# A change to a kernel

A Trainium2 kernel in raw Bass. Each change is traced through the code before it is run; then its result is given, and at the end why.

## The inputs

From the reference program:

~~~python
D_MODEL = 2048
BATCH = 1
SEQ = 256
DEPTH = 2
N_HEADS_MLA = 8
QK_NOPE_DIM = 128
QK_ROPE_DIM = 64
V_HEAD_DIM = 128
Q_LORA_RANK = 512
KV_LORA_RANK = 256
D_MLA = N_HEADS_MLA * V_HEAD_DIM
ROPE_THETA = 10000.0
Q_BLOCK = 128
POOL_WINDOWS = (2, 4, 8, 16)
N_POOL_GROUPS = 4
POOL_GROUP_DIM = 128
D_POOL = N_POOL_GROUPS * POOL_GROUP_DIM
N_CONV_HEADS = 4
CONV_HEAD_DIM = 128
D_CONV = N_CONV_HEADS * CONV_HEAD_DIM
CONV_WIDTH = 3
D_MIX = D_MLA + D_POOL + D_CONV
SPLIT_SIZES = (Q_LORA_RANK, KV_LORA_RANK, QK_ROPE_DIM, D_MLA, D_POOL, D_POOL, D_CONV, D_CONV, D_CONV, D_CONV)
D_IN_PROJ = sum(SPLIT_SIZES)
LN_EPS = 1e-5
RMS_EPS = 1e-6
DEEPNORM_ALPHA = (2 * DEPTH) ** 0.25
DEEPNORM_BETA = (8 * DEPTH) ** -0.25
DEPTH_2 = 1
HEAD_DIM = D_MODEL // 16
FOX_HEADS = 6
SWA_HEADS = 6
SWA_KV_HEADS = 2
MEM_HEADS = 4
MEM_LEN = 256
WINDOW = 128
D_FF = 5632
EPS = 1e-6
NEG_INF = -1e30
FOX_W = FOX_HEADS * HEAD_DIM
SWA_Q_W = SWA_HEADS * HEAD_DIM
MEM_W = MEM_HEADS * HEAD_DIM
def setup_inputs(seed=0):
    out = dict(first_inputs(seed))
    for name, value in second_inputs(seed + 1).items():
        if name != "x":
            out[name + "_2"] = value
    return out
def setup_inputs(seed=0):
    import zlib
    import numpy as np
    out = dict(_drawn_inputs(seed))
    spreads = {}
    factors = {'emb_ln_g': 4.604,
     'emb_ln_b': 4.037,
     'q_norm_g': 8.0,
     'kv_norm_g': 8.0,
     'pool_scale': 3.94,
     'b_out': 18.048,
     'ln_g': 3.582,
     'ln_b': 2.944,
     'ffn1_norm_2': 6.46,
     'mix_norm_2': 6.278,
     'mem_norm_2': 8.0,
     'fox_q_gain_2': 8.0,
     'fox_k_gain_2': 8.0,
     'swa_q_gain_2': 8.0,
     'swa_k_gain_2': 8.0,
     'swa_sinks_2': 31.352,
     'mem_q_gain_2': 8.0,
     'mem_k_gain_2': 8.0,
     'ffn2_norm_2': 7.394}
    for name, (base, spread) in spreads.items():
        noise = np.random.default_rng([zlib.crc32(name.encode()), seed]).standard_normal(out[name].shape)
        drawn = base * np.exp(spread * noise) if base else spread * noise
        out[name] = __import__('jax').numpy.asarray(drawn.astype(out[name].dtype))
    for name, factor in factors.items():
        out[name] = (out[name] * factor).astype(out[name].dtype)
    return out
~~~

## The kernel

This version passes the check below. Parts that the changes do not touch are left out, as marked.

~~~python
from contextlib import ExitStack
import numpy as np
import concourse.bass as bass
from concourse import mybir
F32 = mybir.dt.float32
F32R = mybir.dt.float32r
I32 = mybir.dt.int32
ALU = mybir.AluOpType
ACT = mybir.ActivationFunctionType
AX = mybir.AxisListType
P = 128
D = 2048
S = 256
KT = D // P
TB = S // P
DEPTH = 2
# ... lines 17 to 20 left out
GROUPS = 4
WINDOWS = (2, 4, 8, 16)
FOX, SWA, SWA_KV, MEM = 6, 6, 2, 4
# ... lines 24 to 27 left out
CT = FT // CHUNKS
HALF = CT // 2
# ... lines 30 to 35 stand in the diff
MLA_SCALE = (128 + ROPE) ** -0.5
HEAD_SCALE = 128 ** -0.5
# ... lines 38 to 49 left out
for _name, _width in (
        ("emb_g", KT), ("emb_b", KT), ("ffn1_g", KT), ("mix_g", KT), ("mem_g", KT), ("ffn2_g", KT),
        ("ln_g", DEPTH * KT), ("ln_b", DEPTH * KT), ("b_out", DEPTH * KT),
        ("q_g", DEPTH * KQ), ("kv_g", DEPTH * KKV), ("pool_s", DEPTH * GROUPS), ("conv", DEPTH * 3 * GROUPS),
        ("fox_q", 1), ("fox_k", 1), ("swa_q", 1), ("swa_k", 1), ("mem_q", 1), ("mem_k", 1),
        ("forget", FOX), ("sinks", SWA), ("inv_freq", 1), ("rope_sign", 1), ("count", max(WINDOWS)),
# ... lines 56 to 58 left out
class Region:
    def __init__(self, name, slabs, pieces, tiles, groups):
        self.name, self.n, self.pieces, self.tiles, self.groups = name, slabs, pieces, tiles, groups
        self.blocks = sum(pieces)
def plan():
    regions = []
    for layer in range(DEPTH):
        regions += [
            Region(f"in_a{layer}", 16, (8, 8), 16, 2), Region(f"uq{layer}", 4, (4, 8), 12, 3),
# ... lines 68 to 74 stand in the diff
            regions += [Region("nat0", 4, (8, 8), TB, 2), Region("heads", 24, (8, 8), 6 * TB, 2),
                        Region("nat1", 4, (8, 8), TB, 2), Region("mixout", KT, (8, 8), KT, 2)]
        for c in range(CHUNKS):
            tail = TAIL_TILES if c == CHUNKS - 1 else 0
            regions += [Region(f"up{part}{c}", 2 * CT, (8, 8), 2 * CT, 2),
                        Region(f"wide{part}{c}", WIDE * (KT - tail) // WIDE_TILES, (8, 8), 0, 2)]
            if tail:
                regions.append(Region(f"down{part}{c}", 2 * tail, (6, 5), tail, 2))
    s = t = g = pairs = lows = units = ups = wides = convs = start = 0
    used = {}
    for r in regions:
        r.s0, r.t0, r.g0 = s, t, g
# ... lines 87 to 89 left out
        r.up, r.wide, r.conv = r.name[:2] == "up", r.name[:4] == "wide", r.name[:4] == "conv"
# ... lines 91 to 93 left out
        r.kind = next((k for n, k in (("up", "unit"), ("wide", "unit"), ("conv", "unit"), ("down", "down"), ("uq", "uq"), ("uk", "uk"), ("uv", "uv"),
                                      ("pool", "pool"), ("mem", "natural"), ("nat", "natural"), ("heads", "natural"),
                                      ("out", "natural"))
                       if r.name.startswith(n)), "tile")
        r.layer = int(r.name[-1]) if r.name[-1].isdigit() else 0
# ... lines 99 to 110 left out
        r.span = WIDE if r.wide else 4
        r.unit0, r.up0, r.wide0, r.conv0 = units, ups, wides, convs
# ... lines 113 to 124 left out
REG = {r.name: r for r in REGIONS}
# ... lines 126 to 166 left out
MIX_ORDER = [(2, 0, 1, 3)] * DEPTH + [(0, 1, 2, 3)]
def layer_steps(layer):
# ... lines 169 to 175 stand in the diff
    if layer == 0:
        put(7, "tables")
# ... lines 178 to 189 left out
    put(13, "silu", layer, 0, 4)
    put(24, "silu", layer, 4, 8)
    for h, slot in enumerate((24, 26, 28, 30, 34, 36, 38, 40)):
        head_steps(put, layer * HEADS + h, slot, slot + 4)
# ... lines 194 to 210 stand in the diff
    put(47 + 8, "moments", ln, 1)
    put(47 + 12, "moments", ln, 2)
# ... lines 213 to 218 left out
def mix_steps():
    steps = {}
    def put(slot, *step):
        where = (("nat0", slot) if slot < 4 else ("heads", slot - 4) if slot < 28 else ("nat1", slot - 28)
# ... lines 223 to 232 stand in the diff
        put(slot, "mix_split", DEPTH, c)
    for c in range(len(PAIRS) // 2):
# ... lines 235 to 238 left out
def ffn_steps():
# ... lines 240 to 248 left out
    def put(r, slot, *step):
        if slot >= r.n:
            r, slot = REGIONS[REGIONS.index(r) + 1], slot - r.n
        steps.setdefault((r.name, slot), []).append(step)
    for r in REGIONS:
        for e in range(r.n // WIDE if r.wide else 0):
# ... lines 255 to 260 left out
            if r.name == "wide11" and not last:
                put(r, end + 5, "wide_square", e)
                put(r, end + 6, "wide_fold", e)
                for n in range(WIDE_TILES):
                    put(r, end + 5 + n // 2, "gain", "mix", WIDE_TILES * e + n)
# ... lines 266 to 268 left out
    for kt in range(8, KT):
        put(*((REG["down11"], 6) if kt < 10 else (REG["nat0"], int(kt >= 14))), "gain", "mix", kt)
    put(REG["nat0"], 1, "wide_fold", 3)
    return steps
TURNED_OVER = {("mixout", 2)}
# ... lines 274 to 279 stand in the diff
STEPS = {}
for _l in range(DEPTH):
    STEPS.update(layer_steps(_l))
# ... lines 283 to 285 left out
STEPS[("nat0", 2)] = [("factor", "mix"), ("factor_sum", "mix")]
STEPS.setdefault(("nat0", 3), []).append(("memory_key",))
STEPS = in_order(STEPS)
def build(nc, t):
    with ExitStack() as ctx:
# ... lines 291 to 303 left out
        x_tok = at("x_tok", [P, TB, D], F32, x_at)
        memk = at("memk", [P, MEM, S], F32)
        conv_nat = at("conv_nat", [P, TB, 2 * S], F32, cursor[0] - 4 * S * MEM)
# ... lines 307 to 309 left out
        KB = 1024
# ... lines 311 to 326 left out
        branch = at("branch", [P, 4, S], F32, work + 32 * KB)
# ... lines 328 to 331 left out
        mix = at("mix", [P, KT, S], F32, work + 46 * KB)
        feat = at("feat", [P, 24, S], F32, work)
        v_nat = at("v_nat", [P, TB, (FOX + SWA_KV) * P], F32, work + 24 * KB)
        decay = at("decay", [P, FOX, S], F32, work + 32 * KB)
# ... lines 336 to 372 left out
        cum = at("cum", [P, TB, FOX], F32)
# ... lines 374 to 380 left out
        acc = [bank(f"acc{i}", [P, 2 * S]) for i in range(2)]
# ... lines 382 to 384 left out
        sums = bank("sums", [P, 2 * S])
# ... lines 386 to 394 left out
        stored = sem("stored")
# ... lines 396 to 420 left out
        conv_out, conv_silu, conv_gated, conv_turned = (sem(n) for n in ("conv_out", "conv_silu", "conv_gated", "conv_turned"))
# ... lines 422 to 428 left out
        gated = sem("gated")
# ... lines 430 to 442 left out
        mix_final, mix_h, mix_l = sem("mix_final"), sem("mix_h"), sem("mix_l")
# ... lines 444 to 452 left out
        def walk(eng, slot, between, chain=None):
            for name in ORDER:
                r = REG[name]
                between(name)
                if r.looped:
                    first, span, runs = r.loop
# ... lines 459 to 475 left out
        def last_of_unit(r, k):
            return r.kind == "unit" and k % r.span == r.span - 1
# ... lines 478 to 483 left out
        def halves_till(r, k, i):
            return val(r.unit0 + k // r.span + 1, 1, i)
        def ups_till(r, k, i):
            return val(r.up0 + k // 4, 1, i)
# ... lines 488 to 494 stand in the diff
            pairs = hidden[:, :, :].rearrange("p (u m) s -> p u m s", m=2)
            return pairs[:, val(k // 4 - 1, 1, i), :, :]
# ... lines 497 to 538 left out
        def chunk_there(eng, ln, c, b):
            eng.wait_ge(stored, REG["out" + ln[2:]].t0 + TB * c + b + 1)
# ... lines 541 to 549 left out
        def wait_added(eng, r, kt):
# ... lines 551 to 553 left out
            else:
                eng.wait_ge(stored, r.t0 + kt - tail + 1)
        def mix_split(name):
            return {"out0": 0, "out1": 1}.get(name)
        def tiles_done(r, k, i):
            T = r.t0
# ... lines 560 to 600 left out
        def tile_dest(r, tile):
            if r.name[:4] == "in_a":
                return lat[:, tile, :] if tile < 7 else mix[:, 12 if tile == 15 else tile - 7, :]
            if r.kind == "uq":
                return q[:, tile, :]
            if r.kind == "uk":
# ... lines 607 to 614 stand in the diff
            if n < MLA_ALL:
                h = n % HEADS
# ... lines 617 to 641 left out
        def pool_bank(r, g):
            return (sums, acc[(r.t0 + 1) % 2])[g // 2][:, S * (g % 2):S * (g % 2) + S]
# ... lines 644 to 650 stand in the diff
            return r.kind in ("uq", "uk", "uv")
        def acc_of(r, T):
            if four_banks(r):
                return (acc[0][:, :], acc[1][:, :], flat(score[0][:, :, :]), flat(score[1][:, :, :]))[T % 4]
# ... lines 655 to 661 stand in the diff
            return (prod, up)[T % 2][:, :] if four_banks(r) and T % 4 >= 2 else lowsum[:, T % 2, :]
        def gate_stored(layer, tile):
            if tile < 8:
                return REG[f"in_a{layer}"].t0 + 7 + tile + 1
            if tile < 12:
# ... lines 667 to 673 stand in the diff
            cut = AT["upto"][0]
            for n in range(2 * TB):
                b, w = n // 2, slice(n % 2 * D // 2, (n % 2 + 1) * D // 2)
                eng.dma_start(x_tok[:, b, w], t["x"][:, b, w]).then_inc(x_in[n], 16)
            eng.dma_start(par[:, 0:cut], t["par"][:, 0:cut]).then_inc(par_in, 16)
            def slot(r, k, i):
# ... lines 680 to 691 left out
                if r.name[:4] == "in_b" and k == 1:
                    eng.wait_ge(stored, REG[f"uk{r.layer}"].t0)
# ... lines 694 to 696 left out
                if r.name[:4] == "in_a" and k == 12:
                    eng.wait_ge(stored, r.t0 + 7)
# ... lines 699 to 704 left out
                if r.name[:3] == "out" and k == 8:
                    eng.wait_ge(stored, r.t0 + TB)
# ... lines 707 to 725 left out
        def _(eng):
# ... lines 727 to 738 left out
            def middle_of(r, k):
                if r.name[:4] == "in_a":
                    return 12
# ... lines 742 to 748 stand in the diff
                middle = middle_of(r, k)
                halfway = [x for x in steps if (r.kind in ("tile", "natural") or r.conv) and (
                    r.kind != "natural" and x[0] in ("turn", "mixv", "lat_sum") or x not in SCORES_FIRST and x[0] in ("memory_feature", "scores", "forget_turn", "cum", "decay")
# ... lines 752 to 759 left out
                def bank_free(tile, per):
# ... lines 761 to 763 left out
                    elif r.name == "in_a1" and tile < TB:
                        eng.wait_ge(stored, REG["mem0"].t0 + TB)
                    elif four_banks(r):
                        eng.wait_ge(stored, max(r.t0 + tile - 3, REG[f"in_a{r.layer}"].t0 + 15 + (r.t0 + tile) % 2))
                    elif r.name[:4] == "in_b" and tile < 2:
                        eng.wait_ge(stored, r.t0 + tile - 3)
                    elif r.name[:4] == "in_d" and tile == 0:
# ... lines 771 to 780 stand in the diff
                        eng.wait_ge(shifted, TB * (MLA_ALL + FOX0 + FOX))
                    elif r.name == "mixout" and tile < 4:
                        eng.wait_ge(stored, r.t0)
                    elif r.t0 + tile >= 2:
                        eng.wait_ge(stored, val(r.t0 + tile - 1, per, i))
                    return bank_of(r, tile) if r.kind == "natural" else acc_of(r, r.t0 + tile)
# ... lines 787 to 898 left out
                elif r.kind == "pool":
                    piece_ready(0)
                    piece_ready(1)
                    for g in range(GROUPS):
                        a = pool_bank(r, g)
                        if g == 2:
                            eng.wait_ge(stored, r.t0)
                        eng.wait_ge(pool_ready, GROUPS * r.layer + g + 1)
# ... lines 907 to 920 left out
                else:
                    q_ = k % r.per
                    for piece in range(2):
# ... lines 924 to 928 left out
                        for b in range(TB):
                            tile = TB * (k // r.per) + b
                            a = bank_free(tile, 0) if q_ == 0 and piece == 0 else bank_of(r, tile)
                            for c in range(2 * piece, 2 * piece + 2):
# ... lines 933 to 935 left out
                                if b == 0 and r.name == "nat0":
                                    wait_split(eng, "mix", kt)
# ... lines 938 to 948 left out
            def unit_bank_free(r, u, i):
                if r.name == "up10" and i is None and u == 0:
                    eng.wait_ge(stored, REG["mem1"].t0 + TB)
# ... lines 952 to 955 left out
                else:
                    eng.wait_ge(stored, val(r.t0 + 4 * (u - 1), 4, i))
            def conv_bank_free(r, u, b):
                if u == 0:
                    eng.wait_ge(stored, REG[f"in_d{r.layer}"].t0)
# ... lines 961 to 967 stand in the diff
                elif kind == "lat_sum":
                    eng.wait_ge(lat_folded, a[0] + 1)
                    eng.matmul(sums[:, 0:S], ones, lat_sq[:, 0, :], start=True, stop=True)
                    eng.matmul(sums[:, S:2 * S], ones, lat_sq[:, KQ, :], start=True, stop=True).then_inc(lat_sums, 1)
# ... lines 972 to 990 left out
                elif kind == "forget":
                    for kt in (KT - 2, KT - 1):
                        wait_split(eng, "mix", kt)
                    eng.wait_ge(variance, N_OF["mix"] + 1)
# ... lines 995 to 1016 left out
                elif kind == "decay":
                    pair = a[0]
                    eng.wait_ge(cum_done, 1)
                    if pair:
                        eng.wait_ge(decay_done, pair)
# ... lines 1022 to 1025 left out
                elif kind == "scores":
# ... lines 1027 to 1030 left out
                    if what == "mla":
                        layer = n // HEADS
                        eng.wait_ge(stored, REG[f"in_b{layer}"].t0)
                        eng.wait_ge(roped, 2 * layer + 2)
                    else:
                        eng.wait_ge(stored, REG["heads"].t0)
# ... lines 1037 to 1052 left out
                elif kind == "mixv":
# ... lines 1054 to 1058 left out
                    if what == "fox" and h >= 2:
                        eng.wait_ge(stored, REG["mixout"].t0)
# ... lines 1061 to 1093 left out
        def _(eng):
            def split_high(piece, r, k, i):
# ... lines 1096 to 1102 left out
                to = column_of(r, piece)
                eng.activation(high[:, s % SPLIT, to:to + n * P],
                               raw[:, s % RAW, at_:at_ + n * P], ACT.Copy).then_inc((highs_a, highs_b)[piece], 1)
            def slot(r, k, i):
# ... lines 1107 to 1121 left out
                done = tiles_done(r, k, i)
                early = early_of(r, done, nxt)
                for nth, (tile, per, prod_, pper) in enumerate(done + [(None,) * 4]):
# ... lines 1125 to 1131 left out
                    T = r.t0 + tile
# ... lines 1133 to 1140 left out
                    if four_banks(r):
                        eng.wait_ge(stored, max(T - 3, REG[f"in_a{r.layer}"].t0 + 15 + T % 2))
                    elif T >= 2:
                        eng.wait_ge(stored, val(T - 1, per, i))
# ... lines 1145 to 1150 left out
            def unit_gates(r, k, i):
                eng.wait_ge(unit_scaled, int(r.name[2]))
                eng.wait_ge(stored, val(r.t0 + k, 4, i))
# ... lines 1154 to 1173 left out
            def conv_copies(r, k, i):
                n = r.conv0 + k // r.span
                if n:
                    eng.wait_ge(conv_gated, n)
                for b in range(TB):
                    if b == 0:
                        eng.wait_ge(unit_half, halves_till(r, k, i))
# ... lines 1181 to 1188 stand in the diff
                T, b = r.t0 + tile, tile % TB
                if r.kind == "natural" and b == 0:
# ... lines 1191 to 1223 left out
            def layer_norm(name, fill):
# ... lines 1225 to 1248 left out
                for j in range(KT // 2):
# ... lines 1250 to 1260 left out
                    from_ = [turn_banks[j % 4][:, m * S:(m + 1) * S] for m in range(2)]
# ... lines 1262 to 1306 left out
            def do(kind, *a):
# ... lines 1308 to 1316 left out
                elif kind == "memory":
                    for n in range(*a):
                        src, to, gain, there = memory_tile(n)
                        eng.wait_ge(there, 16)
                        eng.activation(to[:, 0:S], src, ACT.Copy, scale=gain).then_inc(mem_h, 1)
# ... lines 1322 to 1331 left out
                elif kind == "memory_heads":
                    b = a[0]
                    eng.wait_ge(stored, REG["mem1"].t0 + 2 * TB)
# ... lines 1335 to 1349 left out
                elif kind == "gain":
                    name, kt = a
                    gain, source = GAIN_OF[name]
                    if name == "mix":
                        wait_added(eng, REG[source], kt)
                    else:
                        eng.wait_ge(stored, REG[source].t0 + kt + 1)
# ... lines 1357 to 1365 left out
                elif kind == "lat_square":
                    eng.wait_ge(stored, REG[f"in_a{a[0]}"].t0 + KQ + KKV)
                    eng.wait_ge(residual_done, a[0] + 1)
                    eng.activation(lat_sq[:, :, :], lat[:, 0:KQ + KKV, :], ACT.Square).then_inc(lat_sq_done, 1)
# ... lines 1370 to 1375 stand in the diff
                    eng.activation(mix[:, lo:hi, :], mix[:, lo:hi, :], ACT.Silu).then_inc(gated, 1)
                elif kind == "normed":
# ... lines 1378 to 1380 left out
                    for b in range(TB):
                        eng.wait_ge(stored, REG["heads"].t0 + TB * c + b + 1)
# ... lines 1383 to 1388 left out
                elif kind == "feature":
                    c, half = a
                    pair, gain = pair_of(2 * c + half)
                    eng.wait_ge(head_turned, 2 * c + half + 1)
                    eng.activation(flat(pair), sums[:, :], ACT.Copy, scale=p_(gain)).then_inc(pair_done, 1)
# ... lines 1394 to 1421 left out
                elif kind == "mix_split":
                    layer, c = a
                    at_ = MIX_ORDER[layer].index(c)
# ... lines 1425 to 1427 left out
                    elif c == 2:
                        eng.wait_ge(stored, REG[f"in_d{layer}"].t0)
                        eng.wait_ge(scores_done, HEADS * (layer + 1))
                        eng.wait_ge(products, REG[f"in_d{layer}"].g0)
                    elif c == 3:
                        eng.wait_ge(mix_final, layer + 1)
                    else:
                        eng.wait_ge(head_out, HEADS * (layer + 1))
                    eng.activation(mixs[:, 4 * c:4 * c + 4, 0:S], mix[:, 4 * c:4 * c + 4, :], ACT.Copy).then_inc(mix_h, 1)
# ... lines 1437 to 1443 stand in the diff
                if name == "in_a0":
                    layer_norm("emb", None)
# ... lines 1446 to 1449 left out
            def step_(ins):
                nonlocal steps_done
                ins.then_inc(pool_order, 1)
                steps_done += 1
                eng.wait_ge(pool_order, steps_done)
# ... lines 1455 to 1471 left out
        def _(eng):
# ... lines 1473 to 1481 left out
            def slot(r, k, i):
# ... lines 1483 to 1495 left out
                done = tiles_done(r, k, i)
# ... lines 1497 to 1507 left out
            def unit_products(r, k, i):
                for b in range(TB):
                    eng.wait_ge(silu_done, val(2 * r.up0 + k // 2 + b + 1, 2, i))
                    eng.scalar_tensor_tensor(out=unit_prod[:, b, :], in0=unit_bank(r, k, b)[:, S:2 * S],
                                             scalar=unit_stat[:, 2, b:b + 1], in1=unit_silu[:, b, :],
                                             op0=ALU.mult, op1=ALU.mult).then_inc(stored, 2)
            def hidden_turn(r, k, i):
                part = k % 4
                if part == 0:
                    eng.wait_ge(stored, val(r.t0 + k, 4, i))
                from_ = unit_prod[:, :, :].rearrange("p b (m j f) -> p j b m f", m=2, f=QUAD)
                to = unit_turn[:, :, :].rearrange("p m (b q s) -> p q b m s", b=TB, s=QUAD)
# ... lines 1520 to 1524 left out
            def hidden_low(r, k, i):
                eng.wait_ge(unit_high, ups_till(r, k, i))
                pair = hidden_pair(r, k, i)
                eng.tensor_tensor(pair[:, :, S:2 * S], unit_turn[:, :, :], pair[:, :, 0:S].bitcast(F32), ALU.subtract)\
                    .then_inc(hidden_done, 2)
            def store(r, k, i, tile, per):
                T = r.t0 + tile
                first, second = acc_of(r, T)[:, 0:S], lowsum_of(r, T)
# ... lines 1533 to 1543 left out
                def done(ins, and_wait=False):
                    ins.then_inc(stored, 1 + (r.spare if tile == r.tiles - 1 else 0))
                    if and_wait:
# ... lines 1547 to 1553 stand in the diff
                        done(eng.tensor_tensor(stage[:, b, :], bank_of(r, tile), stage[:, b, :], ALU.add))
                        return
                    if r.name == "mem1":
                        done(eng.scalar_tensor_tensor(out=memv[:, b, :], in0=acc[T % 2][:, :], scalar=mem_inv[:, 8 + b:9 + b],
# ... lines 1558 to 1560 left out
                    to, from_ = natural_dest(r, tile)[:, S:2 * S], bank_of(r, tile)[:, S:2 * S]
                    if r.name[:3] == "nat" or r.name == "heads":
                        done(eng.tensor_scalar(to, from_, token[:, 2, b:b + 1], None, ALU.mult))
                    elif r.name == "mem0" and tile < TB:
                        done(eng.tensor_scalar(to, from_, mem_inv[:, 8 + b:9 + b], None, ALU.mult))
                    else:
                        done(eng.tensor_copy(to, from_))
                elif r.kind == "down":
                    xt = x[:, KT - TAIL_TILES + tile, :]
                    step_(eng.scalar_tensor_tensor(out=xt, in0=first, scalar=0.5, in1=xt, op0=ALU.mult, op1=ALU.add))
                    if final_tile:
                        done(eng.scalar_tensor_tensor(out=xt, in0=acc_of(r, T)[:, S:2 * S], scalar=0.5, in1=xt,
                                                      op0=ALU.mult, op1=ALU.add))
                        return
                    done(eng.tensor_tensor(xt, xt, second, ALU.add))
                elif r.name == "mixout":
                    xt = x[:, tile, :]
                    step_(eng.tensor_tensor(xt, first, xt, ALU.add))
                    done(eng.tensor_tensor(xt, xt, second, ALU.add), True)
                    add_squares("ffn2", moment, moment_sq[:, :], xt, tile == KT - 1)
                elif r.kind == "pool":
                    eng.wait_ge(gated, gates_done(r.layer, 8 + tile))
                    ins = eng.scalar_tensor_tensor(out=mix[:, 8 + tile, :], in0=pool_bank(r, tile),
# ... lines 1584 to 1594 stand in the diff
                    eng.wait_ge(moments_in, SQUARE_NORMS.index(name) + 1)
                else:
# ... lines 1597 to 1600 left out
            def variance_of(name):
# ... lines 1602 to 1633 left out
                to = token if name == "mix" else unit_stat
                eng.tensor_scalar(to[:, 0, :], sums[:, 0:TB], 1.0 / D, RMS_EPS, ALU.mult, ALU.add).then_inc(variance, 1)
# ... lines 1636 to 1640 left out
            def rotate(a, b, c, s_, out, out_b, count):
# ... lines 1642 to 1644 left out
                eng.wait_ge(roped, count)
            def do(kind, *a):
# ... lines 1647 to 1651 left out
                elif kind == "memory":
                    for n in range(*a):
                        src, to, gain, _ = memory_tile(n)
# ... lines 1655 to 1688 left out
                elif kind == "residual":
                    layer, c = a
                    w = slice(512 * c, 512 * (c + 1))
                    for b in range(TB):
                        ins = eng.scalar_tensor_tensor(out=x_tok[:, b, w], in0=z[:, b, w], scalar=ALPHA, in1=rows[:, 0, w],
                                                       op0=ALU.mult, op1=ALU.mult)
                    step_(ins)
                    for b in range(TB):
                        ins = eng.tensor_tensor(x_tok[:, b, w], x_tok[:, b, w], rows[:, 1, w], ALU.add)
# ... lines 1698 to 1712 left out
                elif kind == "wide_move":
                    w, first, end = a
                    eng.wait_ge(wide_out, 2 * w + 2)
                    from_ = wide_nat[:, :, :].rearrange("p b (m j f) -> p j b m f", m=WIDE_TILES, f=QUAD)
                    to = wide_turn[:, :, :].rearrange("p m (b q s) -> p q b m s", b=TB, s=QUAD)
# ... lines 1718 to 1727 left out
                elif kind == "wide_fold":
# ... lines 1729 to 1733 left out
                    ins = eng.tensor_tensor(late_moment[:, S:2 * S], late_moment[:, S:2 * S], sq[:, 0, :], ALU.add)
# ... lines 1735 to 1768 left out
                elif kind == "rope_k":
# ... lines 1770 to 1774 left out
                    for half in range(2):
                        a = slice(ROPE * half, ROPE * half + ROPE)
                        ins = eng.tensor_tensor(kr[a, half, :], lat[a, 6, :], lat[a, 7, :], ALU.add)
# ... lines 1778 to 1784 left out
                elif kind == "conv_gate":
                    layer, g = a
                    n = REG[f"conv{layer}"].conv0 + g
                    eng.wait_ge(conv_silu, n)
                    eng.tensor_tensor(conv_prod[:, :, P:S], conv_nat[:, :, P:2 * P], conv_nat[:, :, 2 * P:3 * P], ALU.mult)
                    eng.tensor_tensor(conv_prod[:, :, 0:P], conv_nat[:, :, 0:P], conv_nat[:, :, 3 * P:4 * P], ALU.mult)\
                        .then_inc(conv_gated, 1)
                    eng.wait_ge(conv_gated, n)
# ... lines 1793 to 1799 stand in the diff
                    if half:
                        ins.then_inc(conv_turned, 1)
                elif kind == "conv":
                    layer, g = a
# ... lines 1804 to 1830 stand in the diff
                    src = branch[:, 3, :]
                    eng.wait_ge(stored, REG[f"in_b{layer}"].t0 + 2 * g + 1)
# ... lines 1833 to 1842 left out
                    step_(eng.tensor_tensor(y[:, 0:w], cur[:, 0:w], p_("count", 0, w), ALU.mult))
# ... lines 1844 to 1847 left out
                    eng.wait_ge(pool_ready, GROUPS * layer + g + 1)
# ... lines 1849 to 1859 left out
                elif kind == "forget":
# ... lines 1861 to 1863 left out
                    eng.tensor_tensor(up[both, :], sums[both, 0:S], prod[both, :], ALU.add).then_inc(logit_rows, 1)
# ... lines 1865 to 1876 left out
                elif kind == "cum":
                    eng.wait_ge(cum_sum, 1)
                    eng.tensor_copy(cum[:, :, :], sums[:, 0:8 * TB].rearrange("p (b h) -> p b h", b=TB)[:, :, 0:FOX])
                    eng.tensor_copy(cum_rows[0:FOX, :], sums[0:FOX, S:2 * S]).then_inc(cum_done, 1)
                elif kind == "decay":
                    pair = a[0]
                    eng.wait_ge(decay_sum, pair + 1)
                    eng.tensor_copy(flat(decay[:, 2 * pair:2 * pair + 2, :]), sums[:, :]).then_inc(decay_done, 1)
# ... lines 1885 to 1888 left out
                elif kind == "mix_split":
                    layer, c = a
                    eng.wait_ge(mix_h, 4 * layer + MIX_ORDER[layer].index(c) + 1)
# ... lines 1892 to 1894 left out
                elif kind == "mixv":
# ... lines 1896 to 1898 left out
                    if what == "mla":
                        eng.wait_ge(gated, gates_done(n // HEADS, dest))
                        eng.tensor_tensor(mix[:, dest, :], head_ps[n % 2][:, 0:S], mix[:, dest, :], ALU.mult)\
                            .then_inc(head_out, 1)
                    else:
                        eng.tensor_copy(mix[:, dest, :], head_ps[n % 2][:, 0:S]).then_inc(head_out, 1)
            def shifted_scores(n):
# ... lines 1906 to 1912 left out
                if what == "fox":
                    eng.wait_ge(decay_done, FOX // 2)
                    for b in range(TB):
                        w = keys_seen(what, b)
                        ins = eng.scalar_tensor_tensor(out=pr[:, b, 0:w], in0=sc[:, b, 0:w], scalar=cum[:, b, h:h + 1],
# ... lines 1918 to 1920 left out
                for b in range(TB):
                    w = keys_seen(what, b)
                    to, from_ = pr[:, b, 0:w], sc[:, b, 0:w]
                    if what == "mla":
                        ins = eng.scalar_tensor_tensor(out=to, in0=from_, scalar=MLA_SCALE, in1=causal[:, b, 0:w],
# ... lines 1926 to 1928 left out
                    elif what == "fox":
                        ins = eng.tensor_tensor(to, to, causal[:, b, 0:w], ALU.add)
                    else:
                        ins = eng.scalar_tensor_tensor(out=to, in0=dist[:, b, 0:w], scalar=-slope, in1=from_,
# ... lines 1933 to 2035 left out
            def between(name):
# ... lines 2037 to 2039 left out
                if name == "in_b0":
# ... lines 2041 to 2045 left out
                    step_(eng.tensor_copy(wfs[:, :, 0:FOX], wf_in_k))
                    eng.tensor_tensor(wfs[:, :, FOX:2 * FOX], wf_in_k, wfs[:, :, 0:FOX].bitcast(F32),
# ... lines 2048 to 2054 stand in the diff
                if name in ("wide11", "mixout"):
                    step_(eng.memset((late_moment if name == "wide11" else moment)[:, :], 0.0))
            walk(eng, slot, between, chain)
# ... lines 2058 to 2062 left out
        self.eng, self.sem, self.n, self.i, self.per = eng, sem, 0, None, 0
# ... lines 2064 to 2072 left out
def _tiles(w, columns=None):
    w = w if columns is None else w[:, columns]
    k, n = w.shape
    return np.ascontiguousarray(w.reshape(k // P, P, n // P, P).transpose(2, 1, 0, 3)).reshape(n // P, P, k)
def _rows(w, per, width):
    k, n = w.shape
    a = w.reshape(k // P // per, per, P, n // width, width).transpose(3, 0, 2, 1, 4)
    return np.ascontiguousarray(a).reshape(-1, P, per * width)
def _cols(v):
    return np.asarray(v).reshape(-1, P).T
def _all(v):
    return np.broadcast_to(np.asarray(v).reshape(1, -1), (P, np.size(v)))
def layout(inp):
# ... lines 2086 to 2090 left out
    half = ROPE // 2
    first = [arange(QLAT + KVLAT), starts["kr"] + arange(P) % ROPE, starts["g"] + arange(1024)]
# ... lines 2093 to 2101 stand in the diff
    uq = [_tiles(a["w_uq"][l], np.concatenate([nope] + rope)) for l in range(DEPTH)]
    out["w_uq"] = np.concatenate([u.reshape(4, 3, P, QLAT).transpose(0, 2, 1, 3).reshape(4, P, 3 * QLAT) for u in uq])
    kcols = (arange(HEADS)[:, None] * 2 * P + arange(P)).ravel()
    out["w_uk"] = np.stack([_tiles(a["w_ukv"][l], kcols).transpose(1, 0, 2).reshape(P, -1) for l in range(DEPTH)])
    out["w_uv"] = np.concatenate([_rows(a["w_ukv"][l][:, kcols + P], KKV, 512) for l in range(DEPTH)])
    out["w_pool"] = np.ascontiguousarray(a["w_pool"].transpose(0, 2, 1, 3)).reshape(DEPTH, P, GROUPS * P)
    chunks = [a["w_out"][l].reshape(4, 512, D)[list(MIX_ORDER[l])].reshape(D, D) for l in range(DEPTH)]
    out["w_out"] = np.concatenate([_rows(w, 4, 512) for w in chunks])
    rows = [(a["emb_ln_g"], a["emb_ln_b"], a["b_out"][0]), (a["ln_g"][0], a["ln_b"][0], a["b_out"][1])]
    out["rows"] = np.ascontiguousarray(np.broadcast_to(np.asarray(rows)[:, None], (DEPTH, P, 3, D)))
    for part in ("1", "2"):
        gate_up = [a[f"ffn{part}_{n}_2"][0] for n in ("gate", "up")]
        slabs = np.stack([_tiles(w) for w in gate_up], 1).reshape(2 * FT, P, D)
# ... lines 2115 to 2154 left out
    values = dict(
# ... lines 2156 to 2164 left out
        count=_all(1 / np.arange(1, max(WINDOWS) + 1, dtype=np.float32)),
# ... lines 2166 to 2180 left out
~~~

## The check

Each version is built for the chip and then run in the instruction-level simulator with its race detector on. The run must end, and the outputs must be finite and agree with the reference within bounds. A version can fail by a data race, a semaphore race, a deadlock, NaN or inf, wrong values, a read of memory that it has not written, or a refusal by the build. The simulator fills memory that was never written with NaN and refuses most reads of bytes that still belong to an earlier tile. The race detector takes semaphore waits and drains, with what follows from them, as order. Queue order serves between TensorE's matmuls and transposes, except in the row-tile case below; on another engine it does not order a compute instruction's write after an earlier compute instruction's read, whatever the distance. It also counts as data races, when nothing orders them, two engines on one PSUM bank and 32-partition quadrant, reads included; two matmuls from different row tiles of one tiling mode into one bank and quadrant; and two Pool instructions in which different Q7 cores both read or both write the same 16 partitions, the cores being counted from each operand's start partition. A wait on an engine's compute instruction covers its earlier compute instructions. Most reads of SBUF or PSUM bytes last written under another tensor's name are refused, padding included.

## Change 1, to the kernel above

~~~diff
--- before.py
+++ after.py
@@ -30,6 +30,7 @@
 QUAD = 32
 WIDE = 6
 WIDE_TILES = 4
+CONV_UNITS = 2
 TAIL_TILES = 4
 LN_EPS, RMS_EPS = 1e-5, 1e-6
 ALPHA = (2 * DEPTH) ** 0.25
@@ -68,7 +69,8 @@
             Region(f"uk{layer}", 1, (8, 8), 8, 8), Region(f"uv{layer}", 2, (4, 4), 2 * TB, 2),
             Region(f"in_b{layer}", 8, (8, 8), 8, 2),
             Region(f"in_c{layer}", 2, (8, 8), 2, 2), Region(f"pool{layer}", 1, (2, 2), 4, 4),
-            Region(f"in_d{layer}", 1, (8, 8), 1, 2), Region(f"conv{layer}", 4 * (GROUPS - 1), (8, 8), 0, 2),
+            Region(f"in_d{layer}", 1, (8, 8), 1, 2), Region(f"conv{layer}", 4 * CONV_UNITS, (8, 8), 0, 2),
+            Region(f"in_e{layer}", 4, (8, 8), 4, 2),
             Region(f"out{layer}", KT, (8, 8), 4 * TB, 2), Region(f"mem{layer}", 4, (8, 8), 2 * TB, 2)]
     for part in (1, 2):
         if part == 2:
@@ -169,7 +171,7 @@
     steps = {}
     def put(slot, *step):
         for name, first in (("in_a", 0), ("uq", 16), ("uk", 20), ("uv", 21), ("in_b", 23), ("in_c", 31),
-                            ("pool", 33), ("in_d", 34), ("conv", 35), ("out", 47)):
+                            ("pool", 33), ("in_d", 34), ("conv", 35), ("in_e", 43), ("out", 47)):
             r = REG[f"{name}{layer}"]
             if first <= slot < first + r.n:
                 steps.setdefault((r.name, slot - first), []).append(step)
@@ -194,17 +196,16 @@
     for g in range(GROUPS):
         put(24 + 2 * g if g < 3 else 31, "pool", layer, g)
         put(25 + 2 * g, "silu", layer, 8 + g, 9 + g)
-        if g:
+        if 1 <= g <= CONV_UNITS:
             put(35 + 4 * g, "conv_gate", layer, g)
             put(35 + 4 * g, "conv_move", layer, g, 0)
             put(36 + 4 * g, "conv_move", layer, g, 1)
             put(37 + 4 * g, "conv", layer, g)
         else:
-            put(33, "silu", layer, 12, 13)
-            put(34, "conv", layer, 0)
+            put(33 + 4 * g, "silu", layer, 12 + g, 13 + g)
+            put(34 + 4 * g, "conv", layer, g)
     for slot, c in zip((44, 45), MIX_ORDER[layer]):
         put(slot, "mix_split", layer, c)
-    put(49, "mix_split", layer, MIX_ORDER[layer][3])
     ln = f"ln{layer}"
     put(47 + 4, "shift", ln)
     put(47 + 5, "moments", ln, 0)
@@ -223,10 +224,10 @@
                  if slot < 32 else ("mixout", slot - 32))
         steps.setdefault(where, []).append(step)
     put(3, "forget")
-    put(3, "forget_turn")
-    put(4, "cum")
+    put(4, "forget_turn")
+    put(5, "cum")
     for pair in range(FOX // 2):
-        put(5 + pair, "decay", pair)
+        put(6 + pair, "decay", pair)
     for n, slot in enumerate((10, 11, 12, 13, 14, 15, 18, 19, 20, 21, 22, 23, 26, 27, 30, 30)):
         head_steps(put, MLA_ALL + n, slot, slot + 3 if n < FOX0 + 2 else 32)
     for slot, c in ((25, 0), (29, 1), (31, 2), (32, 3)):
@@ -274,6 +275,7 @@
 for _l in range(DEPTH):
     TURNED_OVER |= {(f"in_a{_l}", 2), (f"in_a{_l}", 10)}
     TURNED_OVER |= {(f"in_b{_l}", k) for k in (0, 2, 4, 6)}
+    TURNED_OVER |= {(f"in_e{_l}", 2)}
 def in_order(steps):
     rank = {"mixv": 0, "turn": 1, "silu": 2, "exps": 2, "shift": 2, "factor": 2, "forget": 2, "square": 3, "headnorm": 3, "scores": 5}
     return {k: sorted(v, key=lambda x: rank.get(x[0], 4)) for k, v in steps.items()}
@@ -488,7 +490,7 @@
         def unit_bank(r, k, b):
             if r.conv:
                 a, c = (acc[(r.t0 + n) % 2][:, :] for n in range(2))
-                return ((a, sums[:, :]), (c, a), (sums[:, :], c))[k // r.span][b]
+                return ((a, sums[:, :]), (c, a))[k // r.span][b]
             n = r.unit_in_part + k // r.span + int(r.name[-2])
             return acc[b][:, :] if n % 2 else flat(score[b][:, :, :])
         def hidden_pair(r, k, i):
@@ -607,8 +609,8 @@
                 return kn[:, tile, :]
             if r.name[:4] == "in_b":
                 return branch[:, 3, :] if tile % 2 == 0 else mix[:, 8 + tile // 2, :]
-            if r.name[:4] in ("in_c", "in_d"):
-                g, e = divmod(tile + (1 if r.name[:4] == "in_c" else 3), 4)
+            if r.name[:4] in ("in_c", "in_d", "in_e"):
+                g, e = divmod(tile + {"in_c": 1, "in_d": 3, "in_e": 4 * GROUPS - 4}[r.name[:4]], 4)
                 return mix[:, 12 + g, :] if e == 0 else branch[:, e - 1, :]
             raise AssertionError(r.name)
         def head_spec(n):
@@ -644,7 +646,9 @@
         def conv_tile(layer, n):
             if n == 0:
                 return REG[f"in_a{layer}"].t0 + 15
-            return REG[f"in_c{layer}"].t0 + n - 1 if n < 3 else REG[f"in_d{layer}"].t0 + n - 3
+            if n < 3:
+                return REG[f"in_c{layer}"].t0 + n - 1
+            return REG[f"in_d{layer}"].t0 if n == 3 else REG[f"in_e{layer}"].t0 + n - 4 * GROUPS + 4
         def after_norm(r):
             return r.name in AFTER_NORM.values()
         def four_banks(r):
@@ -655,7 +659,7 @@
             if r.name == "mixout" and T < r.t0 + 2 or after_norm(r) and r.t0 + 2 <= T < r.t0 + 4 \
                     or r.name == "down11" and T < r.t0 + 2:
                 return flat(score[T % 2][:, :, :])
-            if r.name[:3] == "out" and T == r.t0 + 1:
+            if r.name[:4] == "in_e" and T == r.t0:
                 return sums[:, :]
             return acc[T % 2][:, :]
         def lowsum_of(r, T):
@@ -667,7 +671,7 @@
                 return REG[f"in_b{layer}"].t0 + 2 * (tile - 8) + 2
             return conv_tile(layer, 4 * (tile - 12)) + 1
         def gates_done(layer, tile):
-            return 7 * layer + (tile // 4 + 1 if tile < 8 else tile - 5)
+            return 8 * layer + (tile // 4 + 1 if tile < 8 else min(tile - 5, 8))
         block = ctx.enter_context(nc.Block())
         @block.sync
         def _(eng):
@@ -742,7 +746,9 @@
                 if r.name[:4] == "in_b":
                     return 8 + k // 2
                 if r.conv:
-                    return (8, 9, 10, 11, 11 + 2 * r.layer, 12 + 2 * r.layer, 8)[(k + 1) // 2]
+                    return (8, 9, 10, 11, 11 + 2 * r.layer)[(k + 1) // 2]
+                if r.name[:4] == "in_e":
+                    return (11 + 2 * r.layer, 12 + 2 * r.layer, 12 + 2 * r.layer, 8)[k]
                 return 8
             def slot(r, k, i):
                 steps = steps_at(r, k, i)
@@ -771,10 +777,8 @@
                         eng.wait_ge(stored, REG[f"in_c{r.layer}"].t0 + 1)
                     elif after_norm(r) and i is None and 2 <= tile < 4:
                         wait_split(eng, split_norm(r.name), KT - 1)
-                    elif r.name[:3] == "out" and tile < 4:
-                        if tile == 2:
-                            eng.wait_ge(stored, r.t0 + 1)
-                        eng.wait_ge(conv_out, 2 * REG[f"conv{r.layer}"].conv0 + (4, 5, 5, 6)[tile])
+                    elif r.name[:4] == "in_e" and tile < 3:
+                        eng.wait_ge(conv_out, 2 * REG[f"conv{r.layer}"].conv0 + 2 + tile)
                     elif r.kind == "down" and tile < 2:
                         eng.wait_ge(wide_out, 2 * r.wide0 - 2)
                     elif r.name == "mixout" and tile < 2:
@@ -961,7 +965,7 @@
                 elif u == 1 and b == 0:
                     eng.wait_ge(stored, REG[f"in_d{r.layer}"].t0 + 1)
                 else:
-                    eng.wait_ge(conv_out, 2 * r.conv0 + {(1, 1): 1, (2, 0): 2, (2, 1): 3}[u, b])
+                    eng.wait_ge(conv_out, 2 * r.conv0 + 1)
             def do(kind, *a):
                 if kind == "factor_sum":
                     total_squares(a[0])
@@ -1181,8 +1185,6 @@
                     else:
                         eng.wait_ge(products, r.g0 + 2 * (k + r.span))
                     eng.activation(conv_nat[:, b, :], unit_bank(r, k, b), ACT.Copy).then_inc(conv_out, 1)
-                eng.wait_ge(conv_out, 2 * n + 2)
-                eng.activation(conv_nat[:, :, 0:P], conv_nat[:, :, 0:P], ACT.Silu).then_inc(conv_silu, 1)
             def natural_out(r, k, tile, prod_):
                 if r.quiet:
                     return
@@ -1370,6 +1372,10 @@
                 elif kind == "lat_scale":
                     eng.wait_ge(lat_var, a[0] + 1)
                     eng.activation(scale_b[:, :], scale_a[:, :], ACT.Sqrt).then_inc(lat_root, 1)
+                elif kind == "conv_gate":
+                    n = REG[f"conv{a[0]}"].conv0 + a[1]
+                    eng.wait_ge(conv_out, 2 * n)
+                    eng.activation(conv_nat[:, :, 0:P], conv_nat[:, :, 0:P], ACT.Silu).then_inc(conv_silu, 1)
                 elif kind == "silu":
                     layer, lo, hi = a
                     eng.wait_ge(stored, gate_stored(layer, hi - 1))
@@ -1437,7 +1443,7 @@
             def between(name):
                 if mix_split(name) is not None:
                     n = mix_split(name)
-                    for c in MIX_ORDER[n][2:3]:
+                    for c in MIX_ORDER[n][2:]:
                         do("mix_split", n, c)
                 for n in norms_before(name):
                     do("gain", n, KT - 1)
@@ -1547,7 +1553,7 @@
                         eng.wait_ge(stored, val(T + 1, per, i))
                 if r.name[:3] == "out":
                     b, w = tile % TB, slice(512 * (tile // TB), 512 * (tile // TB + 1))
-                    done(eng.tensor_tensor(z[:, b, w], acc_of(r, T), x_tok[:, b, w], ALU.add))
+                    done(eng.tensor_tensor(z[:, b, w], acc[T % 2][:, :], x_tok[:, b, w], ALU.add))
                 elif r.kind in ("natural", "uv"):
                     b = tile % TB
                     if r.name == "mem1" and tile >= TB:
@@ -1584,11 +1590,19 @@
                                                    scalar=p_("pool_s", GROUPS * r.layer + tile),
                                                    in1=mix[:, 8 + tile, :], op0=ALU.mult, op1=ALU.mult)
                     done(ins, True)
-                elif r.name[:4] == "in_d":
+                elif r.name[:4] == "in_d" or r.name[:4] == "in_e" and tile == 3:
                     done(eng.tensor_tensor(branch[:, 2, :], first, second, ALU.add), True)
-                    step_(eng.tensor_tensor(mix[:, 12, :], mix[:, 12, :], branch[:, 2, :], ALU.mult))
+                    g = tile
+                    ins = eng.tensor_tensor(mix[:, 12 + g, :], mix[:, 12 + g, :], branch[:, 2, :], ALU.mult)
+                    final(ins, r.layer + 1 if g == GROUPS - 1 else None)
                 else:
                     done(eng.tensor_tensor(tile_dest(r, tile), first, second, ALU.add))
+            def final(ins, count):
+                if count:
+                    ins.then_inc(mix_final, 1)
+                    eng.wait_ge(mix_final, count)
+                else:
+                    step_(ins)
             def added(name, ins, last):
                 if last:
                     ins.then_inc(moments_in, 1)
@@ -1793,7 +1807,7 @@
                 elif kind == "conv_move":
                     layer, g, half = a
                     from_ = conv_prod[:, :, :].rearrange("p b (m j f) -> p j b m f", m=2, f=QUAD)
-                    to = branch[:, 0:2, :].rearrange("p m (b q s) -> p q b m s", b=TB, s=QUAD)
+                    to = branch[:, 2:4, :].rearrange("p m (b q s) -> p q b m s", b=TB, s=QUAD)
                     for n in (2 * half, 2 * half + 1):
                         for j in range(P // QUAD):
                             ins = eng.transpose(to[QUAD * j:QUAD * (j + 1), n, :, :, :], from_[QUAD * n:QUAD * (n + 1), j, :, :, :])
@@ -1804,27 +1818,22 @@
                     def tap(w):
                         return p_("conv", (3 * layer + w) * GROUPS + g)
                     y = scale_c[:, 0:S]
-                    if g:
+                    if 1 <= g <= CONV_UNITS:
                         eng.wait_ge(conv_turned, REG[f"conv{layer}"].conv0 + g)
-                        u = branch[:, 1, :]
+                        u = branch[:, 3, :]
                     else:
-                        eng.wait_ge(stored, conv_tile(layer, 2) + 1)
+                        eng.wait_ge(stored, conv_tile(layer, 4 * g + 2) + 1)
                         u = silu_g[:, :]
                         step_(eng.tensor_tensor(u, branch[:, 0, :], branch[:, 1, :], ALU.mult))
                     step_(eng.tensor_scalar(y, u, tap(2), None, ALU.mult))
                     for back in (1, 2):
                         step_(eng.scalar_tensor_tensor(out=y[:, back:S], in0=u[:, 0:S - back], scalar=tap(2 - back),
                                                        in1=y[:, back:S], op0=ALU.mult, op1=ALU.add))
-                    if g:
-                        ins = eng.tensor_tensor(mix[:, 12 + g, :], branch[:, 0, :], y, ALU.mult)
+                    if 1 <= g <= CONV_UNITS:
+                        step_(eng.tensor_tensor(mix[:, 12 + g, :], branch[:, 2, :], y, ALU.mult))
                     else:
-                        eng.wait_ge(gated, gates_done(layer, 12))
-                        ins = eng.tensor_tensor(mix[:, 12, :], mix[:, 12, :], y, ALU.mult)
-                    if g == GROUPS - 1:
-                        ins.then_inc(mix_final, 1)
-                        eng.wait_ge(mix_final, layer + 1)
-                    else:
-                        step_(ins)
+                        eng.wait_ge(gated, gates_done(layer, 12 + g))
+                        step_(eng.tensor_tensor(mix[:, 12 + g, :], mix[:, 12 + g, :], y, ALU.mult))
                 elif kind == "pool":
                     layer, g = a
                     w = WINDOWS[g]
@@ -2048,7 +2057,7 @@
                                       ALU.subtract).then_inc(wf_split, 1)
                 if mix_split(name) is not None:
                     n = mix_split(name)
-                    for c in MIX_ORDER[n][2:3]:
+                    for c in MIX_ORDER[n][2:]:
                         do("mix_split", n, c)
                 for n in norms_before(name):
                     split_low_of(n, KT - 1, GAIN_OF[n][0])
@@ -2093,9 +2102,11 @@
     pools, convs = ([starts[n] + g * P + arange(P) for g in range(GROUPS) for n in names]
                     for names in (("p", "gp"), ("gc", "ch", "cc", "cb")))
     columns = np.concatenate(first + convs[:1] + pools + convs[1:])
-    in_tiles = len(columns) // P - 4 * (GROUPS - 1)
+    to = len(columns) - 512 * (GROUPS - 1 - CONV_UNITS)
+    from_ = to - 512 * CONV_UNITS
     out["w_in"] = np.concatenate([w for l in range(DEPTH) for w in (
-        _tiles(a["w_in"][l], columns[:in_tiles * P]), _rows(a["w_in"][l][:, columns[in_tiles * P:]], 4, 512))])
+        _tiles(a["w_in"][l], columns[:from_]), _rows(a["w_in"][l][:, columns[from_:to]], 4, 512),
+        _tiles(a["w_in"][l], columns[to:]))])
     per = P + ROPE
     nope = (arange(HEADS)[:, None] * per + arange(P)).ravel()
     rope = [(h + HEADS // 2 * (arange(P) // ROPE)) * per + P + arange(P) % ROPE for h in range(HEADS // 2)]
~~~

### Trace

1. The hunks in the diff's order:
   - `CONV_UNITS = 2` is a new constant.
   - `conv{l}` shrinks from 12 slabs to 8. `in_e{l}` is new: 4 slabs, 4 tiles, 2 groups.
   - `layer_steps` maps slots 43..46 to `in_e`. Group 3 uses the tile path (`silu` at 45, `conv` at 46). The `mix_split` at slot 49 goes.
   - `mix_steps` moves `forget_turn`, `cum` and `decay` one slot later.
   - `TURNED_OVER` gains `in_e` slot 2.
   - `unit_bank` has two units. `tile_dest`, `conv_tile` and `acc_of` learn `in_e`: `mix[15]`, `branch[0..1]`, and bank `sums` for its tile 0.
   - `gates_done` counts 8 per layer. `middle_of`, `bank_free` and `conv_bank_free` are retuned.
   - The ScalarE `Silu` on `conv_nat` moves from `conv_copies` to a `conv_gate` step.
   - `between` splits `[2:]` on ScalarE and on the storing engine.
   - The `out` store reads `acc[T % 2]`. The `in_d`/`in_e` store uses `final` and `mix_final`.
   - `conv_move` targets `branch[2:4]`, and `conv` follows.
   - `layout` cuts `w_in` in three.

2. Weights. Columns in tiles: 6 latent + 1 `kr` + 8 gates + 1 `gc0` = 16. Then come 8 pool tiles and 15 conv tiles, 39 in all. `to = len - 512`, `from_ = to - 1024`. The parts are 27 tiles, 8 row slabs and 4 tiles. The regions take 16+8+2+1 = 27, then 8, then 4. `_tiles` gives `[n,128,2048]` and `_rows(…,4,512)` gives `[8,128,2048]`, so they concatenate. The last four columns are `gc3, ch3, cc3, cb3`. The per-region DRAM source lines are left out.

3. Destinations in `in_e`. `divmod(tile+12, 4)` gives tile 0 → (3,0) → `mix[15]`, tile 1 → `branch[0]`, tile 2 → `branch[1]`. Tile 3 is stored to `branch[2]`. These hold gc, ch, cc and cb. `conv` for g=3 takes `branch[0]*branch[1]`, convolves, multiplies by the silu'd `mix[15]`, and the store of tile 3 multiplies by `branch[2]`. The arithmetic matches group 0.

4. Does g=3 wait for the right tiles? `conv_tile(l,14)` is `in_e.t0 + 14 - 16 + 4 = in_e.t0+2`. With +1, tiles 0, 1 and 2 are stored. The conv sits at slot 46 (`in_e` k=3), where tile 3 is stored. `in_d` at k=0 has the same pairing, with conv 0 at slot 34. The order of steps against stores inside a slot is left out. Under a store-first order, group 0 of the passing version would multiply `mix[12]` by cb before the silu wait in `conv`. Steps-first is the reading consistent with that version, and it serves k=3 as well.

5. Gates. Silus per layer are (0,4), (4,8), tiles 8, 9, 10, 11, then 12, then 15, so 8. `gates_done(l,12)` = 8l+7; `gates_done(l,15)` = 8l+min(10,8) = 8l+8; tile 8 gives 8l+3. Issue slots are 13, 24, 25, 27, 29, 31, 33 and 45, in that order. `gate_stored(l,15)` = `conv_tile(l,12)+1` = `in_e.t0+1`, stored around slot 43, before the silu at 45. The counts close.

6. PSUM banks. Let t = `conv.t0` = `in_e.t0`, a = `acc[t%2]`, c = the other. `in_d` uses c. Unit 0 uses a and `sums` after `stored >= in_d.t0`, which covers pool and `in_c`. Unit 1 b=0 uses c after `in_d.t0 + 1`. Unit 1 b=1 uses a after `conv_out >= 2*conv0+1`, the copy of unit 0 b=0. The collapsed dictionary keeps exactly the (1,1) entry.

7. `in_e` tiles. Tile 0 in `sums` waits `conv_out >= 2*conv0+2` (unit 0 b=1 copied). Tile 1 in c waits +3 (unit 1 b=0). Tile 2 in a waits +4 (unit 1 b=1). Tile 3 in c falls to `stored >= T-1` = t+2, so tile 1 is stored. PE writing, ScalarE copying the low part and the final store all go through `acc_of`, and `T == r.t0` holds for all three at tile 0.

8. `out` tiles. `out.t0 = t+4`. Tile 0 in a waits `stored >= t+3`: `in_e` tile 2 is stored. Tile 1 in c waits `stored >= t+4`: tile 3 is stored. The store now names `acc[T % 2]`. `bank_of` is left out; if it goes through `acc_of`, that too now gives `acc[T % 2]`. Removing the `conv_out` waits here is paid by these `stored` waits, because ordered tiles now stand between.

9. Moved silu. `conv_copies` raises `conv_out` by 2 per unit. The new ScalarE step waits `conv_out >= 2n` with n = `conv0+g`, then raises `conv_silu` to n. In layer 0, unit 0 is copied at slot 38 and gated at 39; unit 1 at 42 and 43. Layer 1 has `conv0` = 2 (the `convs` update is left out, but two units per layer follow from 8/4), giving n = 3 and 4. Could the next unit's copy overwrite `conv_nat` before the gate reads it? The copy for unit u waits `conv_gated >= conv0+u`, raised after both products. The deleted wait on `conv_out` reappears in the step, so the pipeline read-after-write stays covered.

10. `branch[2:4]` reuse. `conv_move` for g=1 writes at slots 39 and 40; `branch[2]` was last read by the `in_d` product through `step_`, and `branch[3]` by pool steps before that. g=2 writes at 43 and 44 and is read at 45. `in_e` writes `branch[0]` at 44, `branch[1]` at 45 and `branch[2]` at 46, the last after `conv` g=2's `step_`. With targets 0:2, tile 1 would have overwritten g=2's operand in `branch[0]` before `conv` read it; the move avoids it. m=0 is gc·cb and goes to `branch[2]`; m=1 is ch·cc and goes to `branch[3]`, as `conv` reads them.

11. `silu_g` and `scale_c` are now used at slot 46. `scale_c` was already used at 49. `silu_g` was last used here at 34; its address is left out, so an alias with `mixs` cannot be tested.

12. `mix_final`. Only the `in_e` tile 3 store passes a count: 1 in layer 0, 2 in layer 1. Group 0 uses `step_`. The increment comes after groups 1, 2 and 3 have each ended in a completed `step_`. ScalarE's chunk 3 waits for it before reading `mix[12:16]`.

13. Could `between("out")` lock up? ScalarE does c=1 (waits `head_out`) and c=3 (waits `mix_final`); the other engine then waits `mix_h` of 3 and 4. Both sources are raised in or before slot 46, before that engine enters `between`. Slots 44 and 45 split c=2 and c=0, so the `mix_h` order is 2, 0, 1, 3, equal to `MIX_ORDER`. No cycle shows. Chunk 3 writes `mixs[12:16]` earlier than slot 49, but after all heads and all conv work is waited for.

14. `middle_of` for conv: k=0..7 gives indices 0..4, and the tuple has 5 entries. For `in_e`, k=0..3 has 4 entries.

15. Mix steps. Forget stays at 3, turn at 4 (`heads` 0), cum at 5, decay at 6, 7, 8; the first scores are at 10, and the fox scores wait `decay_done >= 3`. Could decay at slot 8 meet a feature turn, which also lands in `sums`? Heads chunk 0 ends at slot 7, so its turn cannot come earlier than about 8. The decay puts come before the `PAIRS` loop, so a stable sort would favour them inside one slot. The turn's own waits are left out, and this stays a modest risk.

16. Nothing followed to a failure. Operands stay legal: the stores read one PSUM tensor input each, and the new silu is SBUF to SBUF. The riskiest new access is `in_e` tile 0 written into `sums`; `eng.wait_ge(conv_out, 2 * REG[f"conv{r.layer}"].conv0 + 2 + tile)` closes it against the conv copy. The remaining risk lies in left-out lines: decay at 8, the `silu_g` alias and in-slot order. The forecast is a pass.

Verdict before the run: it passes the check (chance of passing: 77 in 100).

### Result

The version passed the check. It also gave the right result on a Trainium2 chip.

## Why change 1 passed

A near version deadlocked:

~~~text
DeadlockException: Deadlock detected!
simulate(): machine quiescent with 42 timeline(s) still parked — deadlock:
  core 0 I-13215: parked on SemWait { wait: SyncWait { sync_type: semaphore, id: 214, ant_name: Some("mix_final"), wait_mode: sem_ge_imm, wait_value: Some(1), wait_reg: None }, receive_overhead_ns: 8 }
  core 0 I-17436: parked on SemWait { wait: SyncWait { sync_type: semaphore, id: 184, ant_name: Some("gated"), wait_mode: sem_ge_imm, wait_value: Some(10), wait_reg: None }, receive_overhead_ns: 7 }
[cut]
~~~

From that version to this one:

~~~diff
--- before.py
+++ after.py
@@ -672,5 +672,5 @@
             return conv_tile(layer, 4 * (tile - 12)) + 1
         def gates_done(layer, tile):
-            return 8 * layer + (tile // 4 + 1 if tile < 8 else tile - 5)
+            return 8 * layer + (tile // 4 + 1 if tile < 8 else min(tile - 5, 8))
         block = ctx.enter_context(nc.Block())
         @block.sync
~~~

The count of gate activations could most easily have broken. Each layer now issues eight `Silu` steps that raise `gated`: two for the first eight gate tiles, four for tiles 8 to 11, one for tile 12 and one for tile 15. Groups 1 and 2 gate inside `conv_nat` and raise `conv_silu` instead, so tiles 13 and 14 add nothing. `min(tile - 5, 8)` gives 7 for tile 12 and 8 for tile 15.

The near version used `tile - 5`, which gives 10 for tile 15 in layer 0. Its message shows a wait for `gated` at 10. That is likely the wait before the group 3 product in `conv`. ScalarE has raised only 8 by then. Its next raise belongs to layer 1, behind `do("mix_split", n, c)` for chunk 3, which waits `mix_final` at `layer + 1`, printed as 1. `mix_final` is raised only by the tile 3 product of `in_e0`, which comes after that `conv`. The two waits close a cycle.

The rule comes from the code and is confirmed by the message: a waited count must be reachable from increments that do not themselves depend on the waiter getting past that wait. With 8, the silu at slot 45 meets the wait before ScalarE reaches chunk 3.

The trace in hindsight. The forecast was right. Step 5 decided it: its eight silus per layer, `8l+7` for tile 12 and `8l+min(10,8)` for tile 15 recount correctly, and it closes the count on which the near version locked. Step 13 tests the `mix_final` side of the cycle but does not join it to `gated`. Step 4 leans on the left-out order of steps and stores, step 8 on `bank_of`, step 11 on the address of `silu_g`, and step 15 on left-out turn waits. The passing run settles these for the simulator's check. The right result on the chip agrees, without proving each ordering by itself.

To carry over. When some groups move to a path that raises a different semaphore, recount the increments left on the old one, and check that every formula giving a wait value from a tile index skips the groups that no longer count.
